# A change to a kernel

A Trainium2 kernel in Tile. Each change is traced through the code before it is run; then its result is given, and at the end why.

## The inputs

From the reference program:

~~~python
D_MODEL = 1024
BATCH = 1
SEQ = 256
DEPTH = 2
N_EVEN = (DEPTH + 1) // 2
N_ODD = DEPTH // 2
DIFF_HEADS = 4
DIFF_QK_DIM = 64
DIFF_V_DIM = 2 * DIFF_QK_DIM
ATTN_Q_BLOCK = 128
MOBA_HEADS = 4
MOBA_HEAD_DIM = 128
MOBA_BLOCK = 256
MOBA_TOPK = 3
MOBA_Q_CHUNK = 64
DIFF_QK_W = DIFF_HEADS * 2 * DIFF_QK_DIM
DIFF_V_W = DIFF_HEADS * DIFF_V_DIM
MOBA_W = MOBA_HEADS * MOBA_HEAD_DIM
HY_IN_W = 2 * DIFF_QK_W + DIFF_V_W + 3 * MOBA_W
HY_MIX_W = DIFF_V_W + MOBA_W
GLA_HEADS = 4
GLA_K_W = D_MODEL // 2
GLA_V_W = D_MODEL
GLA_DK = GLA_K_W // GLA_HEADS
GLA_DV = GLA_V_W // GLA_HEADS
GLA_GATE_RANK = 16
GLA_GATE_NORM = 16.0
GLA_CHUNK = 64
GLA_IN_W = 2 * GLA_K_W + 2 * GLA_V_W + GLA_GATE_RANK
D_FF = 4 * D_MODEL
ROPE_THETA = 10000.0
LN_EPS = 1e-5
RMS_EPS = 1e-5
DEEPNORM_ALPHA = (2 * DEPTH) ** 0.25
DEEPNORM_BETA = (8 * DEPTH) ** -0.25
N_MIXERS = 2
N_ATTN_LAYERS = (DEPTH + 1) // 2
N_POOL_LAYERS = DEPTH // 2
GRID_W = 64
EPS = 1e-6
HEAD_DIM = 64
N_KV_HEADS = 4
def setup_inputs(seed=0):
    out = dict(first_inputs(seed))
    for name, value in second_inputs(seed + 1).items():
        if name != "x":
            out[name + "_2"] = value
    return out
def setup_inputs(seed=0):
    import zlib
    import numpy as np
    out = dict(_drawn_inputs(seed))
    spreads = {}
    factors = {'diff_subln': 8.0,
     'gla_b_gate': 8.0,
     'gla_norm': 8.0,
     'attn_norm_2': 3.687,
     'attn_q_gain_2': 8.0,
     'attn_k_gain_2': 7.687,
     'xattn_norm_2': 7.551,
     'mem_norm_2': 5.282,
     'ffn_conv_b_2': 2.941}
    for name, (base, spread) in spreads.items():
        noise = np.random.default_rng([zlib.crc32(name.encode()), seed]).standard_normal(out[name].shape)
        drawn = base * np.exp(spread * noise) if base else spread * noise
        out[name] = jnp.asarray(drawn.astype(out[name].dtype))
    for name, factor in factors.items():
        out[name] = (out[name] * factor).astype(out[name].dtype)
    return out
~~~

## The kernel

This version passes the check below. Parts that the changes do not touch are left out, as marked.

~~~python
import math
from contextlib import ExitStack, nullcontext
import numpy as np
import concourse.bass as bass
import concourse.tile as tile
from concourse import mybir
from concourse._compat import with_exitstack
import concourse._compat as _compat
def _quiet(msg, *args, **kwargs):
    pass
_compat.warn_once_per_call_stack = _quiet
_compat.log.warn_once_per_call_stack = _quiet
try:
    bass.log.warn_once_per_call_stack = _quiet
except Exception:
    pass
F32 = mybir.dt.float32
F32R = mybir.dt.float32r
BF = mybir.dt.bfloat16
I32 = mybir.dt.int32
AF = mybir.ActivationFunctionType
OP = mybir.AluOpType
AX = mybir.AxisListType
P = 128
S = 256
D = 1024
KT = D // P
ALPHA = 4 ** 0.25
LN_EPS = 1e-5
EPS = 1e-6
NEG = -1e30
# ... lines 32 to 35 left out
LAG = 4
POOL_REACH = 8
WARM = 14
DELAY = 2
PE_ONLY = {mybir.EngineType.PE}
# ... lines 41 to 43 left out
    def __init__(self):
        self.time = None
class Need:
    def __init__(self, *tags, n=1):
        self.tags, self.n = tags, n
class Sched:
    def __init__(self, banks):
        self.clk = 0.0
        self.threads = []
        self.slots = {k: [0.0] * n for k, n in {**banks, **LIMITS}.items()}
        self.n = 0
    def spawn(self, gen, prio=0):
        self.n += 1
        self.threads.append([prio, self.n, gen, self.clk])
    def set(self, ev, lat):
        ev.time = self.clk + lat
    def take(self, tag):
        sl = self.slots[tag]
        sl.remove(min(sl))
    def free(self, tag, lat):
        self.slots[tag].append(self.clk + lat)
    def _when(self, th):
        w = th[3]
        if isinstance(w, Event):
            return math.inf if w.time is None else w.time
        if isinstance(w, Need):
            best = math.inf
            for tag in w.tags:
                sl = sorted(self.slots[tag])
                if len(sl) >= w.n:
                    best = min(best, sl[w.n - 1])
            return best
        return w
    def _send(self, th):
        w = th[3]
        if isinstance(w, Need):
            for tag in w.tags:
                sl = sorted(self.slots[tag])
                if len(sl) >= w.n and sl[w.n - 1] <= self.clk:
                    return tag
        return None
    def run(self):
        while self.threads:
# ... lines 87 to 100 left out
            else:
                th[3] = self.clk + w
def bcast_rows(ap, n):
    return bass.AP(tensor=ap.tensor, offset=ap.offset, ap=[[0, P], [1, n]])
class Stream:
    def __init__(self, g, order, pool, tag, width, bufs_raw, bufs, ahead, lo):
        self.g, self.order, self.pool = g, order, pool
        self.tag, self.width, self.br, self.b, self.ahead, self.lo = tag, width, bufs_raw, bufs, ahead, lo
        self.ready, self.i, self.scaled = [], 0, {}
    def make(self):
# ... lines 111 to 114 left out
        raw = self.pool.tile([P, w], F32, name=f"{t}_raw", tag=f"{t}_raw", bufs=self.br)
# ... lines 116 to 118 left out
        hi = self.pool.tile([P, w], F32R, name=f"{t}_hi", tag=f"{t}_hi", bufs=self.b)
        lo = self.pool.tile([P, w], F32R, name=f"{t}_lo", tag=f"{t}_lo", bufs=self.b)
        nc.scalar.activation(hi, raw, AF.Copy)
        eng = nc.gpsimd if self.lo[self.i] == "P" else nc.vector
        eng.tensor_tensor(lo, raw, hi, op=OP.subtract)
        self.i += 1
        self.ready.append((hi, lo))
    def get(self):
        while len(self.ready) <= self.ahead and self.i < len(self.order):
            self.make()
        return self.ready.pop(0)
def mm(g, out, a, b, start, stop, shared=False):
    n = 1
    for d in b.shape[1:]:
        n *= d
    rate = {F32: 4.0, F32R: 1.0 if n >= 256 else 4.0, BF: 1.0}[b.dtype]
    g.s.clk += max(n, 64) * rate / 2.4 + 1.5
    with g.tc.manual_schedule(engines=PE_ONLY):
        return g.nc.tensor.matmul(out, lhsT=a, rhs=b, start=start, stop=stop, skip_group_check=shared)
def tr(g, out, in_):
    g.s.clk += 108
    with g.tc.manual_schedule(engines=PE_ONLY):
        return g.nc.tensor.transpose(out, in_, g.ident)
def pt(g, tag):
    g.s.take(tag)
    return bank(g, "f" if tag == "t" and g.memkv is None else "b")
def bank(g, tag):
    return g.ps.tile([P, 512], F32, name=f"p{tag}", tag=tag, bufs={"b": 6, "f": 2}[tag])
def small(g, n, name, kind=""):
    return g.sm.tile([P, n], F32, name=name, tag=f"sm{kind}{n}", bufs=6 if kind else 12)
BANKS = {"acc": 4, "s": 2, "t": 2}
LIMITS = {"heads": 2, "decays": 2, "atts": 1}
EV = 1500
RS_C = 1.8352552276023457e-20
RS_C2 = RS_C * RS_C
def rstd_of(g, v, n, kind=""):
    nc = g.nc
    f = small(g, n, "rsf", kind)
    h = small(g, n, "rsh", kind)
    q = small(g, n, "rsq", kind)
    y = small(g, n, "rsy", kind)
    nc.vector.tensor_scalar(f.bitcast(I32), v.bitcast(I32), -1, 1, op0=OP.bitwise_xor, op1=OP.logical_shift_right)
    if n == 1:
        nc.vector.tensor_scalar(f, f, RS_C, None, op0=OP.mult)
        nc.vector.scalar_tensor_tensor(h, f, v, f, op0=OP.mult, op1=OP.mult)
        nc.vector.tensor_scalar(q, h, 0.375, -1.25, op0=OP.mult, op1=OP.add)
        nc.vector.tensor_scalar(q, q, h, 1.875, op0=OP.mult, op1=OP.add)
        nc.vector.tensor_mul(y, q, f)
        nc.vector.scalar_tensor_tensor(h, y, v, y, op0=OP.mult, op1=OP.mult)
    else:
        nc.vector.tensor_scalar(f, f, RS_C, None, op0=OP.mult)
        nc.vector.tensor_mul(h, f, f)
        nc.vector.tensor_mul(h, h, v)
        nc.vector.tensor_scalar(q, h, 0.375, -1.25, op0=OP.mult, op1=OP.add)
        nc.vector.tensor_mul(q, q, h)
        nc.vector.scalar_tensor_tensor(y, q, 1.875, f, op0=OP.add, op1=OP.mult)
        nc.vector.tensor_mul(h, y, y)
        nc.vector.tensor_mul(h, h, v)
    r = small(g, n, "rsr", kind)
    nc.vector.tensor_scalar(q, h, -0.5, 1.5, op0=OP.mult, op1=OP.add)
    nc.vector.tensor_mul(r, q, y)
    return r
def split_ps(g, hi, lo, ps, scale=None):
    nc = g.nc
    if scale is None:
        nc.scalar.activation(hi, ps, AF.Copy)
        nc.vector.tensor_tensor(lo, ps, hi, op=OP.subtract)
    else:
        nc.scalar.activation(hi, ps, AF.Copy, scale=scale)
        nc.vector.scalar_tensor_tensor(lo, ps, scale, hi, op0=OP.mult, op1=OP.subtract)
def split_sb(g, hi, lo, src):
    nc = g.nc
    nc.scalar.activation(hi, src, AF.Copy)
    nc.vector.tensor_tensor(lo, src, hi, op=OP.subtract)
class Act:
    def __init__(self, g):
        self.hi = g.act.tile([P, KT, S], F32R, name="aT_hi", tag="aT_hi", bufs=2)
        self.lo = g.act.tile([P, KT, S], F32R, name="aT_lo", tag="aT_lo", bufs=2)
        self.ev = [Event(), Event()]
def transpose_in(g, z, tok, xT):
    for q in range(2):
        tag = yield Need("t")
        ps = pt(g, tag)
        for j in range(4):
            k = 4 * q + j
            tr(g, ps[:, j * P:(j + 1) * P], z[:, k * P:(k + 1) * P])
        o = (slice(None), slice(4 * q, 4 * q + 4), slice(tok * P, (tok + 1) * P))
        split_ps(g, xT.hi[o], xT.lo[o], ps.rearrange("p (j t) -> p j t", j=4))
        g.s.free(tag, EV)
        yield 0
    g.s.set(xT.ev[tok], 1300)
def load_gain(g, ap):
    t = g.gb.tile([P, D], F32, name="gainb", tag="gainb", bufs=2)
    g.nc.sync.dma_start(t, bcast_rows(ap, D))
    return t
def halves():
    return [slice(0, 512), slice(512, 1024)]
def behind(g, tok):
    return g.tc.issue_after(g.tail_ins) if tok == 1 else nullcontext()
def ln_ops(g, tok, accs, gain, bias, y):
    nc = g.nc
    x = g.x[tok]
    st = g.sm.tile([P, 2, 6], F32, name="bst", tag="bst", bufs=4)
    mv = small(g, 2, "bmv")
    v = small(g, 1, "bv")
    for h, c in enumerate(halves()):
        nc.vector.scalar_tensor_tensor(y[:, c], x[:, c], ALPHA, accs[h], op0=OP.mult, op1=OP.add)
        nc.vector.bn_stats(st[:, h], y[:, c])
    nc.vector.bn_aggr(mv, st)
    nc.vector.tensor_scalar(v, mv[:, 1:2], LN_EPS, None, op0=OP.add)
    r = rstd_of(g, v, 1)
    for c in halves():
        nc.vector.scalar_tensor_tensor(y[:, c], y[:, c], mv[:, 0:1], gain[:, c], op0=OP.subtract, op1=OP.mult)
    for c in halves():
        g.tail_ins = nc.vector.scalar_tensor_tensor(x[:, c], y[:, c], r, bias[:, c], op0=OP.mult, op1=OP.add).ins
def sum_squares(g, tok, h, ss, junk):
    g.nc.scalar.activation(junk[:, halves()[h]], g.x[tok][:, halves()[h]], AF.Square, scale=1.0 / 32, accum_out=ss[:, h:h + 1])
def rms_ops(g, tok, ss, gain, out):
    nc = g.nc
    v = small(g, 1, "bv")
    nc.vector.tensor_scalar(v, ss[:, 0:1], ss[:, 1:2], EPS, op0=OP.add, op1=OP.add)
    r = rstd_of(g, v, 1)
    for c in halves():
        g.tail_ins = nc.vector.scalar_tensor_tensor(out[:, c], g.x[tok][:, c], r, gain[:, c],
                                                    op0=OP.mult, op1=OP.mult).ins
def pre_rms(g, tok, gain, y):
    nc = g.nc
    for c in halves():
        g.tail_ins = nc.vector.tensor_mul(y[:, c], g.x[tok][:, c], gain[:, c]).ins
    ss = small(g, 2, "ssq")
    junk = g.k4("junk")
    for h in range(2):
        sum_squares(g, tok, h, ss, junk)
    v = small(g, 1, "bv")
    nc.vector.tensor_scalar(v, ss[:, 0:1], ss[:, 1:2], EPS, op0=OP.add, op1=OP.add)
    g.r2[tok] = rstd_of(g, v, 1, "r2")
    return y
def b_ln(g, tok, accs, gain, bias, nxt, gain2=None):
    y = g.k4("y")
    with behind(g, tok):
        ln_ops(g, tok, accs, gain, bias, y)
        src = g.x[tok]
        if gain2 is not None:
            src = pre_rms(g, tok, gain2, y)
    for _ in range(2):
        g.s.free("acc", 2000)
    if nxt is not None:
        yield 4200 if gain2 is None else 5200
        yield from transpose_in(g, src, tok, nxt)
def b_rms(g, tok, accs, gain, nxt, out=None):
    nc = g.nc
    x = g.x[tok]
    y = g.k4("y") if out is None else out
    ss = small(g, 2, "ssq")
    with behind(g, tok):
        for h, c in enumerate(halves()):
            nc.vector.tensor_add(x[:, c], x[:, c], accs[h])
            sum_squares(g, tok, h, ss, y)
        rms_ops(g, tok, ss, gain, y)
    for _ in range(2):
        g.s.free("acc", 2000)
    if isinstance(nxt, list):
        yield 3800
        g.s.set(nxt[tok], 0)
    elif nxt is not None:
        yield 3800
        yield from transpose_in(g, y, tok, nxt)
def b_last(g, tok, accs, gain, store):
    nc = g.nc
    x = g.x[tok]
    y = g.k4("y")
    ss = small(g, 2, "ssq")
    v = small(g, 1, "bv")
    with behind(g, tok):
        for h, c in enumerate(halves()):
            nc.vector.tensor_add(x[:, c], x[:, c], accs[h])
            sum_squares(g, tok, h, ss, y)
            nc.gpsimd.tensor_mul(x[:, c], x[:, c], gain[:, c])
        nc.vector.tensor_scalar(v, ss[:, 0:1], ss[:, 1:2], EPS, op0=OP.add, op1=OP.add)
        r = rstd_of(g, v, 1)
        a, b = halves()
        nc.scalar.activation(y[:, a], x[:, a], AF.Copy, scale=r)
        nc.scalar.dma_start(store[:, a], y[:, a])
        g.tail_ins = nc.vector.tensor_scalar(y[:, b], x[:, b], r, None, op0=OP.mult).ins
        nc.sync.dma_start(store[:, b], y[:, b])
    yield 0
def s_gemm(g, out, xT, piece):
    wh, wl = piece
    for k in range(KT):
        c = slice(k * P, (k + 1) * P)
        mm(g, out, wh[:, c], xT.hi[:, k], k == 0, False)
        mm(g, out, wl[:, c], xT.hi[:, k], False, False)
        mm(g, out, wh[:, c], xT.lo[:, k], False, k == KT - 1)
        if k % 2:
            yield 0
def m_group(g, xT, done):
    pieces = []
    for tok in range(2):
        t = slice(tok * P, (tok + 1) * P)
        yield xT.ev[tok]
        tag = yield Need("acc")
        acc = pt(g, tag)
        for q in range(4):
            if tok == 0:
                pieces.append(g.w.get())
            wh, wl = pieces[q]
            for j in range(2):
                k = 2 * q + j
                c = slice(j * 512, (j + 1) * 512)
                mm(g, acc, xT.hi[:, k, t], wh[:, c], k == 0, False)
                mm(g, acc, xT.hi[:, k, t], wl[:, c], False, False)
                mm(g, acc, xT.lo[:, k, t], wh[:, c], False, k == KT - 1)
                yield 0
        g.s.spawn(done(tok, acc))
        yield 0
def m_ktile(g, accs, lhi, llo, piece, first, last):
    wh, wl = piece
    for h, c in enumerate(halves()):
        mm(g, accs[h], lhi, wh[:, c], first, False)
        mm(g, accs[h], lhi, wl[:, c], False, False)
        mm(g, accs[h], llo, wh[:, c], False, last)
        yield 0
def tail_part(g, accs, tok, tail, first=False):
    t = slice(tok * P, (tok + 1) * P)
    for h, c in enumerate(halves()):
        for i, (hi, lo, (wh, wl)) in enumerate(tail):
            mm(g, accs[h], hi[:, t], wh[:, c], False, False)
            mm(g, accs[h], hi[:, t], wl[:, c], False, False)
            mm(g, accs[h], lo[:, t], wh[:, c], False, i == len(tail) - 1)
            yield 0
def take_accs(g):
    yield Need("acc", n=4)
    return [[pt(g, "acc") for _ in range(2)] for _ in range(2)]
def out_proj(g, aT, ready, finish):
    accs = None
    tail = []
    for k in range(KT):
        yield ready[k]
        if accs is None:
            accs = yield from take_accs(g)
            g.out_started = True
            g.prep()
        piece = g.w.get()
        if k >= KT - LAG:
            tail.append((aT.hi[:, k], aT.lo[:, k], piece))
            continue
        for tok in range(2):
            t = slice(tok * P, (tok + 1) * P)
            yield from m_ktile(g, accs[tok], aT.hi[:, k, t], aT.lo[:, k, t], piece, k == 0, False)
    for tok in range(2):
# ... lines 369 to 371 left out
def ffn_plan(n, ng):
    plan = [("M", 0)]
    j = 0
    for i in range(ng, n):
        plan.append(("U", i))
        if i == ng:
            continue
        for _ in range(2):
            if j <= i - DELAY and j < n - LAG - 2:
                plan.append(("D", j))
                j += 1
    return plan + [("D", i) for i in range(j, n - LAG)]
# ... lines 384 to 403 left out
    for tok in range(2):
# ... lines 405 to 407 left out
def ffn_order(ups, downs, ng, per):
    n = len(downs)
    out = []
    for op, i in ffn_plan(n, ng):
        out += {"M": ups[0:4], "U": ups[i * per:(i + 1) * per], "D": downs[i:i + 1]}[op]
    return out + list(downs[n - LAG:])
def heads_T(g, src, dsts, tok, n):
    nc = g.nc
    tag = yield Need("t")
    ps = pt(g, tag)
    for j in range(n):
        tr(g, ps[:, j * P:(j + 1) * P], src[:, j * P:(j + 1) * P])
    for i, dst in enumerate(dsts):
        o = dst[:, 0:n, tok * P:(tok + 1) * P]
        p = ps[:, :n * P].rearrange("p (j t) -> p j t", j=n)
        if len(dsts) == 1:
            nc.scalar.activation(o, p, AF.Copy)
        elif i == 0:
            nc.scalar.activation(o, p, AF.Copy, scale=g.half[:, 0:1])
        else:
            nc.vector.tensor_scalar(o, p, g.half[:, 1:2], None, op0=OP.mult)
    g.s.free(tag, EV)
def stage_hy(g, xT, finish):
    nc, A, s = g.nc, g.A, g.s
    k4, k2 = g.k4, g.k2
    ch = g.big.tile([P, CH_N], F32, name="c_hy", tag="c", bufs=1)
    nc.sync.dma_start(ch, A["c_hy"])
    neg = g.sm.tile([P, P], BF, name="negm", tag="negm", bufs=1)
    nc.vector.tensor_copy(neg, ch[:, 0:P])
    def tab(off, half, tok):
        c = off + tok * 3 * half
        return ch[:, c:c + half], ch[:, c + half:c + 3 * half]
# ... lines 440 to 446 left out
    lam = g.sm.tile([P, 1], F32, name="lam")
# ... lines 448 to 450 left out
    sub = g.sm.tile([P, 1], F32, name="sub")
# ... lines 452 to 455 left out
    Q, EVQ, V = {}, {}, {}
    for name, n in (("dq", 2), ("dk", 1), ("mq", 1), ("mk", 1), ("dv", 0), ("mv", 0)):
        Q[name] = [k4(f"{name}T{i}").rearrange("p (h s) -> p h s", h=4) for i in range(n)]
        EVQ[name] = [Event(), Event()]
        if n == 0:
            V[name] = [k2(f"{name}{t}", F32) for t in range(2)]
    def qk_done(name, off, half):
        nh = 256 // half
        def th(tok, acc):
            cos, sin = tab(off, half, tok)
            ab = k4(name + "ab")
            a, b = ab[:, 0:512], ab[:, 512:1024]
            nc.vector.tensor_tensor(a.rearrange("p (m d) -> p m d", d=half), acc.rearrange("p (m d) -> p m d", d=half),
                                    cos[:, None, :].to_broadcast([P, nh * 2, half]), op=OP.mult)
            v = acc.rearrange("p (h t d) -> p h t d", t=2, d=half)
            bv = b.rearrange("p (h t d) -> p h t d", t=2, d=half)
            for t in range(2):
                nc.vector.tensor_tensor(bv[:, :, t], v[:, :, 1 - t],
                                        sin[:, t * half:(t + 1) * half][:, None, :].to_broadcast([P, nh, half]),
                                        op=OP.mult)
            nc.vector.tensor_tensor(a, a, b, op=OP.add)
            s.free("acc", 2500)
            yield 3200
            yield from heads_T(g, a, Q[name], tok, 4)
            s.set(EVQ[name][tok], EV)
        return th
    def v_done(name):
        def th(tok, acc):
            nc.scalar.activation(V[name][tok], acc, AF.Copy)
            s.free("acc", EV)
            s.set(EVQ[name][tok], EV)
            yield 0
        return th
    o = [k2(f"do{t}").rearrange("p (h d) -> p h d", h=4) for t in range(2)]
    left = [4]
    def mask_scores(ps):
        mm(g, ps, g.identb, neg, False, True)
# ... lines 493 to 527 left out
        for qt, c in ((0, slice(0, P)), (1, slice(P, 384))):
# ... lines 529 to 535 left out
        ps = pt(g, tag)
# ... lines 537 to 568 left out
        ps = pt(g, tag)
# ... lines 570 to 602 left out
        ps = pt(g, tag)
# ... lines 604 to 635 left out
        lo = g.k4("fgl", F32R).rearrange("p (j s) -> p j s", j=4)
# ... lines 637 to 639 left out
        def th(tok, acc):
            r = g.k2("fr", F32)
            nc.scalar.activation(r, acc, AF.Relu)
            nc.vector.tensor_mul(r, r, r)
            s.free("acc", 800)
            yield 1500
            tag = yield Need("t")
            ps = pt(g, tag)
            for j in range(4):
                tr(g, ps[:, j * P:(j + 1) * P], r[:, j * P:(j + 1) * P])
            o = (slice(None), slice(0, 4), slice(tok * P, (tok + 1) * P))
            split_ps(g, hi[o], lo[o], ps.rearrange("p (j t) -> p j t", j=4))
            s.free(tag, EV)
            s.set(evs[tok], 1300)
        yield from m_group(g, xT, th)
        return evs
    def make(i):
        tag = yield Need("s")
        ps = pt(g, tag)
        yield from s_gemm(g, ps[:, 0:S], xT, g.w.get())
        r = g.k2("fr", F32).rearrange("p (a s) -> p a s", a=2)
        h = g.k2("fh", F32R).rearrange("p (a s) -> p a s", a=2)
        nc.scalar.activation(r[:, 0], ps[:, 0:S], AF.Relu)
        act = nc.scalar.activation(h[:, 0], r[:, 0], AF.Square)
        nc.vector.tensor_mul(r[:, 1], r[:, 0], r[:, 0])
        g.mark = act.ins, nc.vector.tensor_sub(h[:, 1], r[:, 1], h[:, 0]).ins
        s.free(tag, EV)
        return h[:, 0], h[:, 1]
    yield from ffn(g, N1, 4, group, make, finish, 0)
def pre_gla(g):
    nc, A = g.nc, g.A
    k4, k2 = g.k4, g.k2
    mats = g.big.tile([P, 9, P], F32R, name="gmats", tag="c", bufs=1)
# ... lines 673 to 680 left out
    gain = k2("ggain", F32)[:, 0:S]
    nc.sync.dma_start(gain, bcast_rows(A["gla_norm"], S))
    return mats, masks, wup, gain
def stage_gla(g, xT, finish):
    nc, A, s = g.nc, g.A, g.s
    k4, k2 = g.k4, g.k2
    g.out_started = False
    mats, masks, wup, gain = g.pre or pre_gla(g)
# ... lines 689 to 693 left out
    qT = k4("gqT").rearrange("p (h s) -> p h s", h=4)
    kT = k4("gkT").rearrange("p (h s) -> p h s", h=4)
# ... lines 696 to 702 left out
    def v_done(c):
        def th(tok, acc):
            nc.scalar.activation(v[tok][:, c * 512:(c + 1) * 512], acc, AF.Copy)
            s.free("acc", EV)
            s.set(ev_v[c][tok], EV)
            yield 0
        return th
    def gates():
# ... lines 711 to 714 left out
        for t in range(2):
# ... lines 716 to 727 left out
            yield 0
    def s_tile(i, dst, scale, ev):
        tag = yield Need("s")
        ps = pt(g, tag)
        yield from s_gemm(g, ps[:, 0:S], xT, g.w.get())
        nc.scalar.activation(dst, ps[:, 0:S], AF.Copy, scale=scale)
        s.free(tag, EV)
        if ev is not None:
            s.set(ev, EV)
    def tags():
        return ("s", "t") if g.out_started else ("acc",)
    def head(h):
# ... lines 740 to 745 left out
        for t in range(2):
            E = k4("gE").rearrange("p (l i) -> p l i", l=8)
# ... lines 748 to 776 left out
        for t in range(2):
# ... lines 778 to 795 left out
            at = g.sm.tile([P, P], F32, name="gat", tag="gat", bufs=4)
# ... lines 797 to 799 left out
        ps = pt(g, tag)
        mm(g, ps[:, 0:P], Fk[0][:, 7], dec[1][:, 7], True, True)
        ab = g.sm.tile([P, P], F32, name="gab", tag="gab", bufs=2)
# ... lines 803 to 822 left out
        for t in range(2):
            nc.vector.scalar_tensor_tensor(o[:, t], po[:, t * S:(t + 1) * S], r[:, t:t + 1], gain,
                                           op0=OP.mult, op1=OP.mult)
        s.free(tag, 4500)
# ... lines 827 to 829 left out
        ps = pt(g, tag)
        for d in range(2):
            for t in range(2):
                tr(g, ps[:, d * S + t * P:d * S + (t + 1) * P], o[:, t, d * P:(d + 1) * P])
        f = k2("gof", F32).rearrange("p (d s) -> p d s", d=2)
        nc.vector.tensor_tensor(f, ps.rearrange("p (d s) -> p d s", d=2), rT[h // 2][:, 2 * (h % 2):2 * (h % 2) + 2], op=OP.mult)
# ... lines 836 to 841 left out
    g.gps = pt(g, tag)
    yield from s_gemm(g, g.gps[:, 0:S], xT, g.w.get())
    s.spawn(gates())
    for h in range(4):
        s.spawn(head(h))
    yield from m_group(g, xT, v_done(1))
    for h in range(4):
        yield from s_tile(h, kT[:, h], 1.0, None)
        yield from s_tile(h, qT[:, h], 128 ** -0.5, ev_kq[h])
    for i in range(KT):
        yield from s_tile(i, rT[i // 4][:, i % 4], 1.0, None)
    for i in range(2):
# ... lines 854 to 856 left out
def pre_attn(g):
    nc, A, k2 = g.nc, g.A, g.k2
    ax = k2("c_ax", F32)[:, 0:256].rearrange("p (t c) -> p t c", t=2)
    nc.sync.dma_start(ax, A["c_ax"].rearrange("p (t c) -> p t c", t=2))
    gains = k2("qkg", F32)[:, 0:128].rearrange("p (a d) -> p a d", a=2)
    nc.sync.dma_start(gains, bcast_rows(A["qk_gain"], 128).rearrange("p (a d) -> p a d", a=2))
    tabs = k2("axtab", F32).rearrange("p (t a c) -> p t a c", t=2, a=2)
    for t in range(2):
        for a in range(2):
            w = tabs[:, t, a]
            nc.vector.tensor_mul(w[:, 0:64], ax[:, t, 0:64], gains[:, a])
            nc.vector.tensor_mul(w[:, 64:96], ax[:, t, 64:96], gains[:, a, 32:64])
            nc.vector.tensor_mul(w[:, 96:128], ax[:, t, 96:128], gains[:, a, 0:32])
    nc.vector.tensor_scalar(tabs[:, :, 0], tabs[:, :, 0], 64 ** -0.5, None, op0=OP.mult)
    return tabs
def stage_attn(g, xT, finish):
    nc, A, s = g.nc, g.A, g.s
    k4, k2 = g.k4, g.k2
    tabs = g.pre or pre_attn(g)
    kT = k2("akT", F32).rearrange("p (j s) -> p j s", j=2)
    qT = [[k4(f"aqT{i}{e}").rearrange("p (h s) -> p h s", h=4) for e in range(2)] for i in range(2)]
    v = k2("av", F32).rearrange("p (t d) -> p t d", t=2)
    aT = Act(g)
    ready = [Event() for _ in range(KT)]
    ev_k = [Event(), Event()]
    ev_q = [[Event(), Event()], [Event(), Event()]]
    def rope(acc, nh, tab):
        n = nh * 64
        a = k2("ara", F32)[:, 0:n]
        b = k2("arb", F32)[:, 0:n]
        nc.vector.tensor_tensor(a.rearrange("p (h d) -> p h d", d=64), acc.rearrange("p (h d) -> p h d", d=64),
                                tab[:, 0:64][:, None, :].to_broadcast([P, nh, 64]), op=OP.mult)
        sv = acc.rearrange("p (h t d) -> p h t d", t=2, d=32)
        bv = b.rearrange("p (h t d) -> p h t d", t=2, d=32)
        for t in range(2):
            nc.vector.tensor_tensor(bv[:, :, t], sv[:, :, 1 - t],
                                    tab[:, 64 + 32 * t:96 + 32 * t][:, None, :].to_broadcast([P, nh, 32]), op=OP.mult)
        nc.vector.tensor_tensor(a, a, b, op=OP.add)
        return a
    def head_rms(acc, nh, tok):
        sq = k2("asq", F32)[:, 0:nh * 64]
        nc.scalar.activation(sq, acc, AF.Square, scale=g.r2[tok])
        vv = small(g, nh, "avv")
        nc.vector.tensor_reduce(vv, sq.rearrange("p (h d) -> p h d", d=64), axis=AX.X, op=OP.add)
        nc.vector.tensor_scalar(vv, vv, 1.0 / 64, EPS, op0=OP.mult, op1=OP.add)
        r = g.sm.tile([P, nh], F32, name="arq", tag=f"arq{nh}", bufs=4 if nh == 8 else 1)
        nc.vector.tensor_scalar(r, rstd_of(g, vv, nh), g.r2[tok], None, op0=OP.mult)
        return r
    def kv_done(tok, acc):
        nc.scalar.activation(v[:, tok], acc[:, S:512], AF.Copy, scale=g.r2[tok])
        a = rope(acc[:, 0:S], 4, tabs[:, tok, 1])
        r = head_rms(acc[:, 0:S], 4, tok)
        ah = a.rearrange("p (h d) -> p h d", d=64)
        nc.vector.tensor_tensor(ah, ah, r[:, :, None].to_broadcast([P, 4, 64]), op=OP.mult)
        s.free("acc", 2000)
        yield 5000
        yield from heads_T(g, a, [kT], tok, 2)
        s.set(ev_k[tok], EV)
    rq = {}
    def q_done(i):
        def th(tok, acc):
            a = rope(acc, 8, tabs[:, tok, 0])
            rq[i, tok] = head_rms(acc, 8, tok)
            s.free("acc", 2500)
            yield 3000
            yield from heads_T(g, a, qT[i], tok, 4)
            s.set(ev_q[i][tok], EV)
        return th
    def attend(i, qt):
        for t in range(2):
            yield ev_k[t]
        yield ev_q[i][qt]
        o = k2("ao", F32).rearrange("p (h d) -> p h d", d=64)
        for j in range(4):
            tag = yield Need("s")
            sc = pt(g, tag)
            for e in range(2):
                mm(g, sc[:, e * S:(e + 1) * S], qT[i][e][:, j, qt * P:(qt + 1) * P], kT[:, i, :], True, True)
            nm = small(g, 2, "anm")
            nc.vector.tensor_reduce(nm, sc.rearrange("p (e k) -> p e k", e=2), axis=AX.X, op=OP.max, negate=True)
            r = rq[i, qt][:, 2 * j:2 * j + 2]
            nc.vector.tensor_mul(nm, nm, r)
            p = k2("ap", F32).rearrange("p (e k) -> p e k", e=2)
            sums = small(g, 2, "asm")
            for e in range(2):
                nc.scalar.activation(p[:, e], sc[:, e * S:(e + 1) * S], AF.Exp, bias=nm[:, e:e + 1],
                                     scale=r[:, e:e + 1], accum_out=sums[:, e:e + 1])
            s.free(tag, 2500)
            yield 2700
            tag = yield Need("t")
            ps = pt(g, tag)
            for e in range(2):
                for k in range(2):
                    c = (2 * e + k) * P
                    tr(g, ps[:, c:c + P], p[:, e, k * P:(k + 1) * P])
            pT = k2("apT", F32)
            nc.scalar.activation(pT, ps, AF.Copy)
            s.free(tag, EV)
            rs = small(g, 2, "ars")
            nc.vector.reciprocal(rs, sums)
            yield 1300
            tag = yield Need("t")
            po = pt(g, tag)
            for e in range(2):
                gk = 2 * i + e
                for k in range(2):
                    c = (2 * e + k) * P
                    mm(g, po[:, e * 64:(e + 1) * 64], pT[:, c:c + P], v[:, k, gk * 64:(gk + 1) * 64], k == 0, k == 1)
            nc.vector.tensor_tensor(o[:, 2 * j:2 * j + 2], po[:, 0:P].rearrange("p (h d) -> p h d", d=64),
                                    rs[:, :, None].to_broadcast([P, 2, 64]), op=OP.mult)
            s.free(tag, EV)
        yield 1000
        tag = yield Need("t")
        ps = pt(g, tag)
        for j in range(4):
            tr(g, ps[:, j * P:(j + 1) * P], o[:, 2 * j:2 * j + 2].rearrange("p h d -> p (h d)"))
        c = (slice(None), slice(4 * i, 4 * i + 4), slice(qt * P, (qt + 1) * P))
        split_ps(g, aT.hi[c], aT.lo[c], ps.rearrange("p (j t) -> p j t", j=4))
        s.free(tag, EV)
        done[i] += 1
        if done[i] == 2:
            for k in range(4):
                s.set(ready[4 * i + k], EV)
    done = [0, 0]
    for i in range(2):
        for qt in range(2):
            s.spawn(attend(i, qt))
    yield from m_group(g, xT, kv_done)
    for i in range(2):
        yield from m_group(g, xT, q_done(i))
    yield from out_proj(g, aT, ready, finish)
class Mem:
    def __init__(self, g, l):
        nc, A = g.nc, g.A
        self.g, self.l, self.n = g, l, 0
        self.hi = g.mem.tile([P, KT, S], F32R, name="mT_hi", tag="mT_hi", bufs=1)
        self.lo = g.mem.tile([P, KT, S], F32R, name="mT_lo", tag="mT_lo", bufs=1)
        kT = g.mem.tile([P, KT, S], F32, name="mkT", tag="mkT", bufs=1)
        v = g.mem.tile([P, 2, D], F32, name="mv", tag="mv", bufs=1)
        g.memkv[l] = (kT, v)
        self.kT, self.v = kT, v
        gain = kT.rearrange("p k s -> p (k s)")[:, 0:D]
# ... lines 999 to 1013 left out
        nc, hi, lo, v, kT = g.nc, self.hi, self.lo, self.v, self.kT
        self.n += 1
        ps = bank(g, "f")
# ... lines 1017 to 1051 left out
    def rest(self):
        clk = self.g.s.clk
        with self.g.tc.high_priority(offset=-1000000):
            while self.n < 12:
                self.step()
        self.g.s.clk = clk
MEM_STEPS = (9, 11)
def with_mem(g, l, i, n):
    if g.memkv is None or l >= g.mem_layers:
        return
    first, last = 8, n - 4
    if i == first - 4:
        g.m = Mem(g, l)
    if first <= i <= last:
        while g.m.n < MEM_STEPS[l] * (i - first + 1) // (last - first + 1):
            g.m.step()
    if i == last:
        g.m.rest()
def stage_xattn(g, l, xT, finish):
    nc, s = g.nc, g.s
    k4, k2 = g.k4, g.k2
    g.out_started = False
    qT = [k4(f"xqT{i}").rearrange("p (h s) -> p h s", h=4) for i in range(2)]
# ... lines 1075 to 1077 left out
    def tags():
        return ("t",) if g.out_started else ("t", "acc")
    def head(h):
        yield ev_q[h]
        kT, v = g.memkv[l]
        tag = yield Need(*tags())
        sc = pt(g, tag)
        for qt in range(2):
# ... lines 1086 to 1093 left out
        for qt in range(2):
# ... lines 1095 to 1097 left out
        for qt in range(2):
# ... lines 1099 to 1102 left out
        ps = pt(g, tag)
# ... lines 1104 to 1122 left out
    def q_done(tok, acc):
        q = k2("xq", F32)
        nc.scalar.activation(q, acc, AF.Copy, scale=1.0 / 16)
        s.free("acc", 800)
        yield 900
        yield from heads_T(g, q, [qT[0]], tok, 4)
        if tok == 1:
            for h in range(2):
                s.set(ev_q[h], EV)
# ... lines 1132 to 1134 left out
        ps = pt(g, tag)
# ... lines 1136 to 1141 left out
def stage_cffn(g, l, xT, finish):
    nc, A, s = g.nc, g.A, g.s
    cw = g.sm.tile([P, 2 * N2, 4], F32, name="convp", tag="convp", bufs=1)
    nc.sync.dma_start(cw, A["conv"][l].rearrange("p (n c) -> p n c", c=4))
    def conv(j, c, ps):
        nc.scalar.activation(c, ps, AF.Identity, bias=cw[:, j, 3:4], scale=cw[:, j, 1:2])
        nc.vector.scalar_tensor_tensor(c[:, 1:S], ps[:, 0:S - 1], cw[:, j, 0:1], c[:, 1:S], op0=OP.mult, op1=OP.add)
        nc.vector.scalar_tensor_tensor(c[:, 0:S - 1], ps[:, 1:S], cw[:, j, 2:3], c[:, 0:S - 1],
                                       op0=OP.mult, op1=OP.add)
    def gate(a, b):
        act = nc.scalar.activation(a, a, AF.Silu)
        g.mark = act.ins, nc.vector.tensor_mul(a, a, b).ins
        h = g.k2("fh", F32R).rearrange("p (a s) -> p a s", a=2)
        split_sb(g, h[:, 0], h[:, 1], a)
        return h[:, 0], h[:, 1]
    def pair():
        c = g.k2("cc", F32).rearrange("p (a s) -> p a s", a=2)
        return c[:, 0], c[:, 1]
# ... lines 1160 to 1162 left out
        def th(tok, acc):
            u.append(g.k2("cu", F32))
            nc.scalar.activation(u[tok], acc, AF.Copy)
            s.free("acc", 800)
            if tok == 0:
                return
            yield 900
            for i in range(2):
                tag = yield Need("t")
                ps = pt(g, tag)
                for e in range(2):
                    for t in range(2):
                        tr(g, ps[:, e * S + t * P:e * S + (t + 1) * P], u[t][:, (2 * i + e) * P:(2 * i + e + 1) * P])
                c = pair()
                for e in range(2):
                    conv(2 * i + e, c[e], ps[:, e * S:(e + 1) * S])
                s.free(tag, 2000)
                hs[i] = gate(*c)
                yield 0
            s.set(ev[0], 3500)
        yield from m_group(g, xT, th)
        return ev
    def make(i):
        c = pair()
        for e in range(2):
            tag = yield Need("s")
            ps = pt(g, tag)
            yield from s_gemm(g, ps[:, 0:S], xT, g.w.get())
            conv(2 * i + e, c[e], ps[:, 0:S])
            s.free(tag, 2000)
        return gate(*c)
    yield from ffn(g, N2, 2, group, make, finish, l + 1)
def scale_pool(g, scale, e):
    def do(raw):
        w = raw.rearrange("p (g k c) -> p g k c", g=2, k=2)
        v = scale[:, e * 512:(e + 1) * 512].rearrange("p (g c) -> p g c", g=2)
        g.nc.gpsimd.tensor_tensor(w, w, v[:, :, None, :].to_broadcast([P, 2, 2, S]), op=OP.mult)
    return do
def stage_pool(g, z, ev_z, pm, finish):
# ... lines 1202 to 1204 left out
    ps = []
    reach = (slice(0, P + POOL_REACH), slice(P - POOL_REACH, S))
    for t in range(2):
# ... lines 1208 to 1219 left out
        yield 0
    pieces = [g.w.get() for _ in range(2)]
    for tok in range(2):
        yield Need("acc", n=2)
        accs = [pt(g, "acc") for _ in range(2)]
        t = slice(tok * P, (tok + 1) * P)
        for gr in range(4):
            wh, wl = pieces[gr // 2]
            o = accs[gr // 2][:, (gr % 2) * S:(gr % 2 + 1) * S]
            for k in range(2):
                c = slice(((gr % 2) * 2 + k) * S, ((gr % 2) * 2 + k + 1) * S)
                mm(g, o, aT.hi[:, 2 * gr + k, t], wh[:, c], k == 0, False)
                mm(g, o, aT.hi[:, 2 * gr + k, t], wl[:, c], False, False)
                mm(g, o, aT.lo[:, 2 * gr + k, t], wh[:, c], False, k == 1)
        s.spawn(finish(tok, accs))
        yield 0
def main_line(g, out, first, last):
    nc, tc, A, s = g.nc, g.tc, g.A, g.s
    def scratch(stack, n4, n2):
        pool = stack.enter_context(tc.tile_pool(name="scr", bufs=1, reuse_waits="tile"))
        g.big = pool
        g.k4 = lambda name, dt=F32: pool.tile([P, 1024], dt, name=name, tag="k4", bufs=n4)
        g.k2 = lambda name, dt=F32: pool.tile([P, 512], dt, name=name, tag="k2", bufs=n2)
    st1 = ExitStack()
    if first <= 2:
        scratch(st1, 14, 12)
    xT = Act(g)
    if first == 4:
        g4 = load_gain(g, A["attn_norm_2"])
    for t in range(2):
        src = g.x[t]
        if first == 4:
            src = g.sm.tile([P, D], F32, name=f"z4{t}")
            pre_rms(g, t, g4, src)
        s.spawn(transpose_in(g, src, t, xT))
    g.memkv = None
    g.mem_layers = 2 if last >= 8 else 1 if last >= 5 else 0
    st2 = ExitStack()
    for i in range(first, last + 1):
        if i == max(first, 3):
            st1.close()
            if last >= 5:
                g.mem = st2.enter_context(tc.tile_pool(name="mem", bufs=1, reuse_waits="tile"))
                fo = []
                for ap in mem_order(A, 0) + mem_order(A, 1):
                    fo += [ap[:, 0:512], ap[:, 512:1024]]
                g.fw = Stream(g, fo, g.mem, "fw", 512, 3, 3, 2, "D" * len(fo))
                g.memkv = [None, None]
            scratch(st2, 4, 11)
        nxt = Act(g) if i not in (6, 9) else None
        if i == last and last < 9:
            nxt = None
        c = {}
        if i < 4:
            def prep(i=i, c=c):
                which = "mix" if i % 2 == 0 else "ffn"
                c["gain"] = load_gain(g, A[f"ln_{which}_g"][i // 2])
                c["bias"] = load_gain(g, A[f"ln_{which}_b"][i // 2])
                c["gain2"] = None
                if i == 3 and last > 3:
                    c["gain2"] = g.k4("gain2")
                    nc.sync.dma_start(c["gain2"], bcast_rows(A["attn_norm_2"], D))
                if i < last and i in (1, 3):
                    g.pre = (pre_gla, pre_attn)[i // 2](g)
            def fin(tok, accs, c=c, nxt=nxt):
                return b_ln(g, tok, accs, c["gain"], c["bias"], nxt, c["gain2"])
            g.prep = prep
            yield from (stage_hy, stage_ffn, stage_gla, stage_ffn)[i](g, xT, fin)
        else:
            def prep(i=i, c=c):
                c["gain"] = load_gain(g, {4: A["xattn_norm_2"][0], 5: A["ffn_norm_2"][0], 6: A["pool_norm_2"],
                                          7: A["xattn_norm_2"][1], 8: A["ffn_norm_2"][1], 9: A["final_norm_2"]}[i])
                if i == 6:
                    scale = load_gain(g, A["pool_scale_2"])
                    for e in range(2):
                        g.w.scaled[g.pool_at + e] = scale_pool(g, scale, e)
                    for gi in range(4):
                        pm.append(g.k2(f"pm{gi}").rearrange("p (t s) -> p t s", t=2))
                        nc.sync.dma_start(pm[gi], A["c_pool"][:, gi * 512:(gi + 1) * 512].rearrange(
                            "p (t s) -> p t s", t=2))
            if i == 6:
                zt = [g.k4(f"pz{t}") for t in range(2)]
                ev_z = [Event(), Event()]
                pm = []
            def fin(tok, accs, i=i, c=c, nxt=nxt):
                if i == 6:
                    return b_rms(g, tok, accs, c["gain"], ev_z, out=zt[tok])
                if i == 9:
                    return b_last(g, tok, accs, c["gain"], out[tok * P:(tok + 1) * P])
                return b_rms(g, tok, accs, c["gain"], nxt)
            g.prep = prep
            if i == 4:
# ... lines 1312 to 1315 left out
            elif i in (6, 9):
                yield from stage_cffn(g, (i - 6) // 3, xT, fin)
            else:
                yield from stage_pool(g, zt, ev_z, pm, fin)
        xT = nxt
    yield 20000
    if last < 9:
        for t in range(2):
            nc.sync.dma_start(out[t * P:(t + 1) * P], g.x[t])
    st2.close()
    if first <= 2 and last < 3:
        st1.close()
@with_exitstack
def build(ctx, tc, A, out, first=0, last=9):
    nc = tc.nc
    g = Ctx()
    g.nc, g.tc, g.A = nc, tc, A
    g.s = Sched(BANKS)
    nc.scalar.preload_act_table_set("natural_log_exp_and_others")
    def pool(name, space=None):
        kw = {} if space is None else {"space": space}
        return ctx.enter_context(tc.tile_pool(name=name, bufs=1, **kw))
    cp = pool("const")
# ... lines 1339 to 1343 left out
    g.ps = pool("psum", bass.MemoryType.PSUM)
    order, lo = [], ""
# ... lines 1346 to 1352 left out
    lo = "DPD" + lo[3:]
# ... lines 1354 to 1357 left out
    g.ident = cp.tile([P, P], F32, name="ident")
    g.identb = cp.tile([P, P], BF, name="identb")
    g.half = cp.tile([P, 2], F32, name="half")
    nc.sync.dma_start(g.ident, A["c_ident"])
    g.x = [g.xp.tile([P, D], F32, name=f"x{t}") for t in range(2)]
    for c in halves():
        nc.sync.dma_start(g.x[0][:, c], A["x"][0:P, c])
    for _ in range(2):
        g.w.make()
    nc.sync.dma_start(g.x[1], A["x"][P:S])
    for _ in range(2):
# ... lines 1369 to 1373 left out
    warm = cp.tile([P, P], BF, name="warm")
    nc.gpsimd.memset(warm, 0.0)
    ps = bank(g, "f")
    for _ in range(WARM):
        nc.tensor.matmul(ps, lhsT=warm, rhs=warm[:, None, :].to_broadcast([P, 4, P]), start=True, stop=True)
    g.s.spawn(main_line(g, out, first, last), 5)
    g.s.run()
CH_DQ = P
CH_DK = CH_DQ + 2 * 3 * 32
CH_MQ = CH_DK + 2 * 3 * 32
CH_MK = CH_MQ + 2 * 3 * 64
CH_N = CH_MK + 2 * 3 * 64
LO_HEAD, LO_MID, LO_TAIL = "PDPPPP", "DPP", "PPPPPDPD"
def lo_engines(n):
    mid = max(n - len(LO_HEAD) - len(LO_TAIL), 0)
    if n > 32:
        m = (LO_MID * mid)[:mid]
    else:
        m = "P" * mid
    return (LO_HEAD + m + LO_TAIL)[-n:]
def main_orders(A):
    def pieces(name, a=0, b=None):
        ap = A[name]
        return [ap[i] for i in range(a, ap.shape[0] if b is None else b)]
    def layer(name, l, n):
        return pieces(name, l * n, (l + 1) * n)
# ... lines 1400 to 1411 left out
def mem_order(A, l):
    ap = A["w_kv"]
    return [ap[l * 16 + i] for i in range(16)]
def _s_pieces(w):
    n = w.shape[1] // P
    return np.ascontiguousarray(w.reshape(KT, P, n, P).transpose(2, 1, 0, 3)).reshape(n, P, KT * P)
def _m_pieces(w, width):
    n = w.shape[1] // width
    j = 1024 // width
    a = w.reshape(KT // j, j, P, n, width).transpose(3, 0, 2, 1, 4)
    return np.ascontiguousarray(a).reshape(-1, P, 1024)
def _ms_pieces(w):
    return np.concatenate([_m_pieces(w[:, 0:512], 512), _s_pieces(w[:, 512:])], axis=0)
def _rope(dim):
    inv = (1.0 / (np.float32(10000.0) ** (np.arange(0, dim, 2, dtype=np.float32) / np.float32(dim)))).astype(np.float32)
    ang = np.arange(S, dtype=np.float32)[:, None] * inv[None, :]
    return np.cos(ang).astype(np.float32), np.sin(ang).astype(np.float32)
def _tok(a):
    return a.reshape(2, P, -1).transpose(1, 0, 2).reshape(P, -1)
# ... lines 1431 to 1434 left out
    for dim in (64, 128):
# ... lines 1436 to 1460 left out
        lo = np.clip(s - win // 2, 0, S)
# ... lines 1462 to 1467 left out
def layout(I):
    I = {k: np.asarray(v) for k, v in I.items()}
# ... lines 1470 to 1497 left out
    dims = np.arange(64).reshape(2, 2, 16).transpose(1, 0, 2).reshape(64)
# ... lines 1499 to 1525 left out
def kernel(**inputs):
# ... lines 1527 to 1530 left out
    A, sent = {}, {}
    for name, a in arrays.items():
        sent[f"in_{name}"] = a
        A[name] = nc.dram_tensor(f"in_{name}", a.shape, mybir.dt.from_np(a.dtype), kind="ExternalInput").ap()
    out = nc.dram_tensor("out", (S, D), F32, kind="ExternalOutput").ap()
# ... lines 1536 to 1540 left out
~~~

## The check

Each version is built for the chip and then run in the instruction-level simulator with its race detector on. The run must end, and the outputs must be finite and agree with the reference within bounds. A version can fail by a data race, a semaphore race, a deadlock, NaN or inf, wrong values, a read of memory that it has not written, or a refusal by the build. The simulator fills memory that was never written with NaN and refuses most reads of bytes that still belong to an earlier tile. Tile gives a tile its slot at its first write; tiles of one tag take their slots in the order in which the code first writes them, while other ready work may be reordered; a deadlock over slots is found when the kernel is built.

## Change 1, to the kernel above

~~~diff
--- before.py
+++ after.py
@@ -873,8 +873,10 @@
     nc, A, s = g.nc, g.A, g.s
     k4, k2 = g.k4, g.k2
     tabs = g.pre or pre_attn(g)
-    kT = k2("akT", F32).rearrange("p (j s) -> p j s", j=2)
-    qT = [[k4(f"aqT{i}{e}").rearrange("p (h s) -> p h s", h=4) for e in range(2)] for i in range(2)]
+    kk = k4("akk", F32R).rearrange("p (h s) -> p h s", h=4)
+    ql = [k4(f"aql{t}", F32R).rearrange("p (h s) -> p h s", h=8) for t in range(2)]
+    for t in range(2):
+        nc.gpsimd.memset(ql[t][64:P].bitcast(F32), 0.0)
     v = k2("av", F32).rearrange("p (t d) -> p t d", t=2)
     aT = Act(g)
     ready = [Event() for _ in range(KT)]
@@ -910,16 +912,36 @@
         nc.vector.tensor_tensor(ah, ah, r[:, :, None].to_broadcast([P, 4, 64]), op=OP.mult)
         s.free("acc", 2000)
         yield 5000
-        yield from heads_T(g, a, [kT], tok, 2)
+        tag = yield Need("t")
+        ps = twice_T(a, tag, 0)
+        o = kk[:, :, tok * P:(tok + 1) * P]
+        t = k2("akh", F32R).rearrange("p (h s) -> p h s", h=4)
+        nc.scalar.activation(o[0:64], ps[0:64], AF.Copy)
+        nc.scalar.activation(t[64:P], ps[64:P], AF.Copy)
+        nc.vector.tensor_tensor(o[64:P], ps[64:P], t[64:P], op=OP.subtract)
+        s.free(tag, EV)
         s.set(ev_k[tok], EV)
-    rq = {}
+    def twice_T(a, tag, h0):
+        ps = pt(g, tag)
+        for j in range(4):
+            c = (h0 + j) * 64
+            tr(g, ps[:, j * P:(j + 1) * P], a[:, None, c:c + 64].to_broadcast([P, 2, 64]))
+        return ps.rearrange("p (h s) -> p h s", h=4)
+    rq, qh = {}, {}
     def q_done(i):
         def th(tok, acc):
             a = rope(acc, 8, tabs[:, tok, 0])
             rq[i, tok] = head_rms(acc, 8, tok)
             s.free("acc", 2500)
             yield 3000
-            yield from heads_T(g, a, qT[i], tok, 4)
+            qh[i, tok] = k4("aqh", F32R).rearrange("p (h s) -> p h s", h=8)
+            for h in (0, 4):
+                tag = yield Need("t")
+                ps = twice_T(a, tag, h)
+                o = qh[i, tok][:, h:h + 4]
+                nc.scalar.activation(o, ps, AF.Copy)
+                nc.vector.tensor_tensor(ql[tok][0:64, h:h + 4], ps[0:64], o[0:64], op=OP.subtract)
+                s.free(tag, EV)
             s.set(ev_q[i][tok], EV)
         return th
     def attend(i, qt):
@@ -931,7 +953,9 @@
             tag = yield Need("s")
             sc = pt(g, tag)
             for e in range(2):
-                mm(g, sc[:, e * S:(e + 1) * S], qT[i][e][:, j, qt * P:(qt + 1) * P], kT[:, i, :], True, True)
+                c = sc[:, e * S:(e + 1) * S]
+                mm(g, c, qh[i, qt][:, 2 * j + e], kk[:, 2 * i + e], True, False)
+                mm(g, c, ql[qt][:, 2 * j + e], kk[:, 2 * i + e], False, True)
             nm = small(g, 2, "anm")
             nc.vector.tensor_reduce(nm, sc.rearrange("p (e k) -> p e k", e=2), axis=AX.X, op=OP.max, negate=True)
             r = rq[i, qt][:, 2 * j:2 * j + 2]
@@ -1265,7 +1289,7 @@
                     fo += [ap[:, 0:512], ap[:, 512:1024]]
                 g.fw = Stream(g, fo, g.mem, "fw", 512, 3, 3, 2, "D" * len(fo))
                 g.memkv = [None, None]
-            scratch(st2, 4, 11)
+            scratch(st2, 5, 9)
         nxt = Act(g) if i not in (6, 9) else None
         if i == last and last < 9:
             nxt = None
~~~

### Trace

1. The hunks, in order.
   - Hunk 1: `kT` (k2) and four `aqT` (k4) go. In come `kk` (k4, F32R, [128,4,256]) and `ql[0]`, `ql[1]` (k4, F32R, [128,8,128]), with GpSimd memsets of partitions 64 to 127.
   - Hunk 2: `kv_done` transposes each K head twice into one "t" bank and writes high rows 0-63 and low rows 64-127 of `kk`, through a k2 tile `akh`.
   - Hunk 2, continued: `twice_T` is new. `q_done` takes a k4 tile `aqh` per (i, tok), writes it, and writes rows 0-63 of `ql[tok]`.
   - Hunk 3: each score is now two matmuls, `qh` then `ql`, both against `kk`.
   - Hunk 4: `scratch(st2, 4, 11)` becomes `(5, 9)`.

2. Hunk 4, space. A k4 slot is 1024 × 4 = 4096 bytes per partition and a k2 slot is 2048. The change is +4096 − 4096 = 0, so the pool does not grow.

3. Hunk 1, legality and coverage. `ql[t][64:P]` lies in SBUF, which GpSimd may write. Rows 64-127 are zeroed for all eight heads, and rows 0-63 are written in `q_done` for heads 0-3 and 4-7. Whole `ql[t]` is therefore written before a traced read that follows `ev_q`. The slices start at partition 64 or 0.

4. Hunk 2, K side. `a[:, None, c:c+64].to_broadcast([P, 2, 64])` gives 128 columns, so the transposed head appears on partitions 0-63 and again on 64-127. Four heads of 128 fp32 columns fill 2 KiB, one bank. `o[0:64]` receives the rounded K and `o[64:P]` receives K minus rounded K, taken from `t[64:P]`, which the preceding ScalarE copy wrote. Both tokens cover columns 0-127 and 128-255 of `kk`, and `attend` waits on both `ev_k`.

5. Hunk 3, arithmetic. `qh` holds rounded q on both halves. The first matmul gives q_hi·k_hi + q_hi·k_lo. The second has q_lo over k_hi and zero over k_lo, so it adds q_lo·k_hi. Start is True then False within one 256-column output, and the two e groups run one after the other in the bank. A later start clears only bits, not the finished half's data, as the Trainium skill's PSUM page states. The product is right if `ql` holds the matching i.

6. Question: does `ql` hold the matching i? `ql[tok]` has no index i: `q_done(0)` and `q_done(1)` both write `ql[tok][0:64, h:h + 4]`. The old code had `qT[i][e]`, separate for each i. So `attend(0, qt)` must be traced through j = 3 before `q_done(1)` is traced for the same token. No event says so: `q_done(1)` waits only for its accumulator, `yield 3000` and a "t" slot.

7. The order of tracing comes from the printed costs (the body of `run` is partly left out; its visible waiting rules are `_when` and `_send`). Take zero at the start of the kv group.
   - One token of `m_group` is 24 matmuls of 512 F32R columns: 24 × 214.8 = 5156 ns.
   - kv tok 0 ends near 5.2 µs and tok 1 near 10.3 µs. `kv_done(1)` transposes near 15.3 µs and `ev_k[1]` fires near 17.3 µs.
   - q group 0 tok 0 ends near 15.9 µs; 3000 later come eight transposes at 108 ns, and `ev_q[0][0]` fires near 21.3 µs.
   - q group 0 tok 1 ends near 21.5 µs, then q group 1 tok 0 starts at once on the main line.

8. `attend(0, 0)` from 21.3 µs. Each j costs 4 × 108 ns for scores, `yield 2700`, 4 × 108 ns of transposes, `yield 1300`, and 4 × 108 ns of value matmuls: about 5.3 µs before any slot wait. Score matmuls are traced near 21.3, 26.6, 31.9 and 37.2 µs for j = 0 to 3.

9. `q_done(1)` tok 0. The main line needs 5.2 µs of its own from 21.5 µs, plus about 0.9 µs of `q_done(0)` tok 1 transposes and a few attend bursts of about 0.4 µs each. It ends near 28 to 30 µs; 3000 later the body runs near 31 to 33 µs. That precedes j = 3 of `attend(0, 0)` by several microseconds. Waits for a "t" slot lengthen the attend thread too, which needs "t" twice per j.

10. Could slots hold the trace back? `Need("t")` counts only PSUM tags. k4 is not in `BANKS` or `LIMITS`, so nothing in `Sched` knows that k4 slots are used up.

11. k4 slots by hand, five of them. Earlier `gain2`, `y` and `junk` tiles of stage 3 end with its `b_ln`. Then come `ql[0]`, `ql[1]`, `kk`, `qh[0,0]`, `qh[0,1]`: five live tiles. `kk` and both `ql` are read until the last attend. The sixth tile is `qh[1,0]`, first written by `nc.scalar.activation(o, ps, AF.Copy)`. Its slot can come only from `qh[0,0]` or `qh[0,1]`, each after its last reader, the j = 3 score matmul of `attend(0, 0)` or `attend(0, 1)`. `attend(0, 1)` starts later still, near 27 µs.

12. Closing the cycle. In trace order, `q_done(1)` tok 0 at h = 4 writes `ql[0][0:64, 4:8]` from `o`, a slice of `qh[1,0]`. Afterwards `attend(0, 0)` at j = 3 reads `ql[0][:, 6]` and `ql[0][:, 7]`, so those matmuls wait for that write. The write waits for the copy into `qh[1,0]`; the copy waits for a slot; `qh[0,0]` gives its slot up only after the j = 3 matmuls. The other candidate, `qh[0,1]`, waits for `attend(0, 1)` j = 3, which is traced later still. The ring likely has no exit.

13. k2 tiles, briefly. Nine slots serve `axtab`, `av`, two or more `ao`, and short-lived `ara`, `arb`, `asq`, `akh`, `ap`, `apT`; `akT` is gone. That is tight, but no second cycle is established here.

14. Weighing. The first fault met is the slot ring of steps 11 and 12, found at build. Had there been more k4 slots, the reuse in step 6 would instead feed group 1's low parts into group 0's scores, a smaller value error. The residual doubt is the unprinted part of `run`, against a margin of several microseconds. The forecast is a deadlock.

Verdict before the run: it deadlocks (chance of passing: 6 in 100).

### Result

The version was refused by the build.

~~~text
AssertionError: matmul: the stationary operand (lhsT) lowers to [[512, 128], [0, 2], [1, 64]], which must be a [K, M] pattern with exactly one free dimension (got 3 dims including the partition dim); slice or rearrange lhsT so its free dims merge (the compiler back end: "RHS AP can only have one free dimension")
  line 95, in run: w = th[2].send(self._send(th))
  line 916, in kv_done: ps = twice_T(a, tag, 0)
  line 928, in twice_T: tr(g, ps[:, j * P:(j + 1) * P], a[:, None, c:c + 64].to_broadcast([P, 2, 64]))
  line 141, in tr: return g.nc.tensor.transpose(out, in_, g.ident)
~~~

## Trying a fix

The message refuses the transpose in `twice_T`. `tr` passes `in_` as the stationary operand, and `a[:, None, c:c + 64].to_broadcast([P, 2, 64])` lowers to `[[512, 128], [0, 2], [1, 64]]`: 512 is the row of `a`, 128 its partitions, and steps 0 and 1 cannot merge into one free dimension. `twice_T` also serves `q_done`, so one cure mends both callers: VectorE writes four heads twice into a dense k2 tile, 4 × 2 × 64 = 512 columns, and each transpose takes 128 adjacent ones. Behind it stands the ring of steps 11 and 12: `ql[tok]` is shared by both i, and a sixth k4 tile is wanted before `attend(0, tok)` has traced its last scores. An `Event` set after those scores, awaited by `q_done(1)` before it writes, supplies the missing order within five k4 slots.

~~~diff
--- before.py
+++ after.py
@@ -924,9 +924,13 @@
     def twice_T(a, tag, h0):
         ps = pt(g, tag)
+        d = k2("atw", F32)
+        src = a[:, h0 * 64:(h0 + 4) * 64].rearrange("p (h d) -> p h d", d=64)
+        nc.vector.tensor_copy(d.rearrange("p (h r d) -> p h r d", h=4, r=2),
+                              src[:, :, None, :].to_broadcast([P, 4, 2, 64]))
         for j in range(4):
-            c = (h0 + j) * 64
-            tr(g, ps[:, j * P:(j + 1) * P], a[:, None, c:c + 64].to_broadcast([P, 2, 64]))
+            tr(g, ps[:, j * P:(j + 1) * P], d[:, j * P:(j + 1) * P])
         return ps.rearrange("p (h s) -> p h s", h=4)
     rq, qh = {}, {}
+    scored = [Event(), Event()]
     def q_done(i):
         def th(tok, acc):
@@ -935,4 +939,6 @@
             s.free("acc", 2500)
             yield 3000
+            if i == 1:
+                yield scored[tok]
             qh[i, tok] = k4("aqh", F32R).rearrange("p (h s) -> p h s", h=8)
             for h in (0, 4):
@@ -957,4 +963,6 @@
                 mm(g, c, qh[i, qt][:, 2 * j + e], kk[:, 2 * i + e], True, False)
                 mm(g, c, ql[qt][:, 2 * j + e], kk[:, 2 * i + e], False, True)
+            if i == 0 and j == 3:
+                s.set(scored[qt], 0)
             nm = small(g, 2, "anm")
             nc.vector.tensor_reduce(nm, sc.rearrange("p (e k) -> p e k", e=2), axis=AX.X, op=OP.max, negate=True)
~~~

Every stationary operand now has one free dimension, and group 1 writes `ql[tok]` and its `qh` only after group 0's last score reads are traced, so the k4 ring opens. The wait cannot close a cycle in `Sched`, since `attend(0, qt)` never waits for group 1. The new tile adds a k2 holder: a hand count in the attention stage reaches all nine slots. Later stages also lost two k2 slots, among them stage 6 with its four `pm` tiles, so a k2 deadlock remains the chief risk. Chance of passing: 50 in 100.

The patched version passed the check.

The run confirms that dense 128-column operands cure the refusal, and the doubled layout of the change is kept; the patched version was not run on a chip. The pass also shows that nine k2 slots do not deadlock. It does not show that the ring would have closed: that rests on timing estimates, with part of `run` left out, and the `scored` wait was not tested alone.

## Why change 1 failed

The deciding rule is the one that the build's refusal states: a stationary operand (outside the DoubleRow modes) lowers to a pattern with exactly one free dimension, however many elements its view covers. Two free dimensions that each count more than one merge only if the outer step equals inner count times inner step. Before the change `heads_T` transposed `src[:, j * P:(j + 1) * P]`, adjacent columns with step 1, which kept the rule. The call asserts while `kv_done` is traced, before Tile schedules anything.

On a chip. The build refuses this version, so no program exists and nothing reaches a chip.

The trace in hindsight. Step 4 failed. It concluded from the broadcast view that it "gives 128 columns" and went on to the subtraction. It never wrote out the steps, nor asked which operand of `transpose` the view becomes. Step 3's legality check covered only the memset and slices.

Step 14 therefore ranked the slot ring first, though the operand is refused before `q_done` writes any `aqh` tile. The ring of steps 11 and 12 was never run without the `scored` wait. Its count of five live k4 tiles agrees with the printed lines, and the reuse of `ql[tok]` for both i was a real concern, but its trace order rests on estimates. The patched version keeps five k4 slots and both shared `ql` tiles, and fixes the order with an event instead of relying on those estimates.

To carry over. When a change feeds a broadcast or rearranged view to a transpose or as `lhsT`, write its [step, count] list and check that the free dimensions merge into one. A step-0 repeat in front of a step-1 run of 64 does not merge.
